# A change to a kernel

A Trainium2 kernel in Tile. Each change is traced through the code before it is run; then its result is given, and at the end why.

## The inputs

From the reference program:

~~~python
D_MODEL = 1024
BATCH = 1
SEQ = 256
DEPTH = 1
HEAD_DIM = 64
ROPE_THETA = 10000.0
RMS_EPS = 1e-6
Q_BLOCK = 128
A_HEADS = 8
A_KV_HEADS = 2
IDX_HEADS = 4
IDX_DIM = 64
TOPK_MAX = 256
B_PATTERNS = ((128, 1), (512, 4), (2048, 16))
B_N_GROUPS = 3
B_HEADS = 8
MEM_LEN = 256
M_HEADS = 4
M_HEAD_DIM = 128
BRANCH_WIDTH = 512
N_BRANCHES = 3
MOE_GROUPS = 4
EXPERTS_PER_GROUP = 4
N_EXPERTS = 16
MOE_TOPK = 2
EXPERT_HIDDEN = 512
IN_SPLITS = (512, 128, 128, 256, 64, 4, 1536, 1536, 1536, 512)
IN_WIDTH = 6212
DEPTH_2 = 2
CHUNK = 64
EPS = 1e-6
A_HEADS_2 = D_MODEL // 128
A_DK = 64
A_DV = 64
B_HEADS_2 = D_MODEL // 128
B_DH = 64
C_DH = 64
C_DV = 2 * C_DH
C_HEADS = D_MODEL // C_DV
N_GROUPS = 4
EXPERTS_PER_GROUP_2 = 8
TOP_K_IN_GROUP = 2
D_EXPERT = D_MODEL // 2
N_EVEN = (DEPTH_2 + 1) // 2
N_ODD = DEPTH_2 // 2
EVEN_IN = sum(_EVEN_COLS)
EVEN_SPLITS = tuple(int(c) for c in np.cumsum(_EVEN_COLS)[:-1])
EVEN_OUT = A_HEADS_2 * A_DV + B_HEADS_2 * B_DH
def setup_inputs(seed=0):
    out = dict(first_inputs(seed))
    for name, value in second_inputs(seed + 1).items():
        if name != "x":
            out[name + "_2"] = value
    return out
def setup_inputs(seed=0):
    import zlib
    import numpy as np
    out = dict(_drawn_inputs(seed))
    spreads = {}
    factors = {'g_mem': 7.676,
     'b_group': 4.673,
     'b_sub': 13.22,
     'hgrn_out_norm_2': 2.913,
     'fox_q_norm_2': 4.097,
     'fox_k_norm_2': 5.473,
     'diff_q_norm_2': 3.128,
     'diff_k_norm_2': 2.743,
     'diff_lambda_q1_2': 49.171,
     'diff_lambda_k1_2': 26.229,
     'diff_subln_2': 3.009,
     'diff_lambda_q2_2': 8.0,
     'diff_lambda_k2_2': 8.0,
     'g_ffn': 3.895}
    for name, (base, spread) in spreads.items():
        noise = np.random.default_rng([zlib.crc32(name.encode()), seed]).standard_normal(out[name].shape)
        drawn = base * np.exp(spread * noise) if base else spread * noise
        out[name] = jnp.asarray(drawn.astype(out[name].dtype))
    for name, factor in factors.items():
        out[name] = (out[name] * factor).astype(out[name].dtype)
    return out
~~~

## The kernel

This version passes the check below. Parts that the changes do not touch are left out, as marked.

~~~python
import math
from contextlib import ExitStack
import numpy as np
import concourse.bass as bass
import concourse.tile as tile
from concourse import mybir
from concourse._compat import with_exitstack
F32 = mybir.dt.float32
F32R = mybir.dt.float32r
I32 = mybir.dt.int32
U32 = mybir.dt.uint32
AF = mybir.ActivationFunctionType
OP = mybir.AluOpType
AX = mybir.AxisListType
PSUM = bass.MemoryType.PSUM
T = 256
D = 1024
EPS = 1e-6
NEG = -1.0e30
TAKEN = -3.0e38
PI = math.pi
STG = 2
CAP1 = 64
CAP2 = 32
LAMBDA_INIT = 0.8 - 0.6 * math.exp(-0.3 * 1)
def _constants():
# ... lines 27 to 34 left out
    cols["caus"] = caus
    chunk = np.zeros((128, 256))
    chunk[:, 128:] = np.where(p[None, :] // 64 <= p[:, None] // 64, 0.0, NEG)
    cols["chunk"] = chunk
    cols["iota1"] = np.broadcast_to(np.arange(1, 65)[None, :], (128, 64))
    cols["iotae"] = np.broadcast_to(np.arange(32)[None, :], (128, 32))
    half = 32
    inv = (10000.0 ** (-np.arange(half) / half)).astype(np.float32)
    pos = np.arange(T, dtype=np.float32)
    ang = (pos[:, None] * inv[None, :]).astype(np.float32)
    c, sn = np.cos(ang.astype(np.float64)), np.sin(ang.astype(np.float64))
    for t in range(2):
        cols["cos%d" % t] = c[t * 128:(t + 1) * 128]
        cols["sin%d" % t] = sn[t * 128:(t + 1) * 128]
        cols["nsin%d" % t] = -sn[t * 128:(t + 1) * 128]
    cols["inv"] = np.broadcast_to(inv[None, :], (128, half))
    cols["end"] = np.zeros((128, 0))
    back = (128 + p)[:, None] - k[None, :]
    m = []
    for w, d in ((128, 1), (512, 4), (2048, 16)):
        ok = (back >= 0) & (back <= w) & (back % d == 0)
        m.append(np.where(ok, 0.0, NEG))
    cols["dil"] = np.concatenate(m, axis=1)
    lev = []
    s, t = p[:, None], p[None, :]
    for m in (64, 32, 16, 8, 4, 2, 1):
        lev.append((s // (2 * m) == t // (2 * m)) & (s % (2 * m) < m) & (t % (2 * m) >= m))
    lev.append(s == t)
    cols["lev"] = np.concatenate([x.astype(np.float64) for x in lev], axis=1)
    off, parts, at = {}, [], 0
    for n, v in cols.items():
        v = np.asarray(v, dtype=np.float32)
        off[n] = (at, v.shape[1])
        parts.append(v)
        at += v.shape[1]
    return np.ascontiguousarray(np.concatenate(parts, axis=1)), off
CONST, COFF = _constants()
def shaped(x, shape, off=0):
    v = x[:shape[0], off:off + int(np.prod(shape[1:]))]
    if len(shape) == 3:
        v = v.rearrange("p (a b) -> p a b", a=shape[1])
    elif len(shape) == 4:
        v = v.rearrange("p (a b c) -> p a b c", a=shape[1], b=shape[2])
    return v
def flat(x):
    return x.rearrange("p a b -> p (a b)") if len(x.shape) == 3 else x
class Ring:
    def __init__(self, core, words, slots=1, dtype=F32, name="ring"):
        self.pieces, self.at = [], 0
        for _ in range(slots):
            x = core.t("w", [128, 4096], name=name, dtype=dtype)
            self.pieces += [x[:, o:o + words] for o in range(0, 4096 - words + 1, words)]
    def get(self, shape):
        x = self.pieces[self.at % len(self.pieces)]
        self.at += 1
        return shaped(x, shape)
def rows_bcast(ap, off, n, parts=128):
    return bass.AP(tensor=ap.tensor, offset=ap.offset + off, ap=[[0, parts], [1, n]])
class Core:
    def __init__(self, ctx, tc, a):
        self.tc, self.nc, self.a = tc, tc.nc, a
        pool = lambda n, **kw: ctx.enter_context(tc.tile_pool(name=n, bufs=1, **kw))
        self.sb = pool("sb")
        self.pp = pool("pp", space=PSUM)
        self.c = {}
        self.cst = a["cst"]
    SB = {"w": (4096, 10), "s2": (512, 7), "s1": (256, 7), "s0": (64, 20), "h": (2048, 1)}
    def t(self, tag, shape, name=None, dtype=F32):
        n = int(np.prod(shape[1:]))
        size, bufs = self.SB[tag]
        assert n <= size, (tag, shape)
        x = self.sb.tile([128, size], dtype, name=name or tag, tag=tag, bufs=bufs)
        return shaped(x, shape)
    PSB = {"mm": (512, 3), "tr": (512, 2), "at": (512, 2), "pv": (512, 1)}
    def ps(self, tag, shape, name=None):
        n = int(np.prod(shape[1:]))
        size, bufs = self.PSB[tag]
        assert n <= size, (tag, shape)
        x = self.pp.tile([128, size], F32, name=name or tag, tag=tag, bufs=bufs)
        return shaped(x, shape)
    def load_const(self, name, dst):
        o, w = COFF[name]
        self.nc.gpsimd.dma_start(dst, self.cst[:, o:o + w])
        self.c[name] = dst
    def wload(self, src, k=8):
        f = src.shape[-1]
        x = self.t("w", [128, k, f], name="w")
        self.nc.sync.dma_start(x, src.rearrange("(p k) f -> p k f", k=k))
        return x
    def rstd(self, ss, n, width=1):
        nc = self.nc
        r = self.t("s0", [128, width], name="rstd")
        nc.scalar.activation(r, ss, AF.Sqrt, bias=self.eps1, scale=1.0 / n)
        nc.vector.reciprocal(r, r)
        return r
    def stats(self, h):
        ss = self.t("s0", [128, 2], name="ss")
        for t in range(2):
            junk = self.work.get([128, D])
            self.nc.scalar.activation(junk, flat(h[t]), AF.Square, accum_out=ss[:, t:t + 1])
        return self.rstd(ss, float(D), 2)
    def tposed(self, src, dst, t, gain=None, engine=0):
        nc = self.nc
        n = src.shape[1]
        for k0 in range(0, n, 4):
            m = min(4, n - k0)
            p = self.ps("tr", [128, m, 128])
            for k in range(m):
                nc.tensor.transpose(p[:, k, :], src[:, k0 + k, :], self.c["ident"])
            d = dst[:, k0:k0 + m, t * 128:(t + 1) * 128]
            if gain is not None:
                nc.vector.tensor_tensor(d, p, gain[:, k0:k0 + m, None].to_broadcast([128, m, 128]), op=OP.mult)
            elif (k0 // 4 + engine) % 2:
                nc.vector.tensor_copy(d, p)
            else:
                nc.scalar.activation(d, p, AF.Copy)
    def split(self, hl, src, at):
        nc = self.nc
        hi, lo = at(hl[0]), at(hl[1])
        nc.scalar.activation(hi, src, AF.Copy)
        nc.vector.tensor_tensor(lo, src, hi.bitcast(F32), op=OP.subtract)
    def pair(self, n, x=None, off=0, name="pair"):
        if x is None:
            x = self.t("w", [128, 4096], name=name, dtype=F32R)
        return [shaped(x, [128, n, T], off), shaped(x, [128, n, T], off + n * T)]
    def tpair(self, src, hl, t, gain=None):
        nc = self.nc
        n = src.shape[1]
        for k0 in range(0, n, 4):
            m = min(4, n - k0)
            p = self.ps("tr", [128, m, 128])
            for k in range(m):
                nc.tensor.transpose(p[:, k, :], src[:, k0 + k, :], self.c["ident"])
            if gain is not None:
                x = self.t("s2", [128, m, 128], name="tg")
                nc.vector.tensor_tensor(x, p, gain[:, k0:k0 + m, None].to_broadcast([128, m, 128]), op=OP.mult)
                p = x
            self.split(hl, p, lambda d: d[:, k0:k0 + m, t * 128:(t + 1) * 128])
    def rows_pair(self, h, gain, name="nT"):
        hl = self.pair(8, name=name)
        for t in range(2):
            self.tpair(h[t], hl, t, gain=gain)
        return hl
    def parts(self, w, j, c0, n):
        hl = [self.stage.get([128, n]) for _ in range(2)]
        self.split(hl, w[:, j, c0:c0 + n], lambda d: d)
        return hl
    def proj(self, xhl, w, n, c0=0):
        k = w.shape[1]
        p = [self.ps("mm", [128, n]) for _ in range(2)]
        for j in range(k):
            wh, wl = self.parts(w, j, c0, n)
            for t in range(2):
                xh, xl = (x[:, j, t * 128:(t + 1) * 128] for x in xhl)
                nc = self.nc
                nc.tensor.matmul(p[t], xh, wh, start=(j == 0), stop=False)
                nc.tensor.matmul(p[t], xl, wh, start=False, stop=False)
                nc.tensor.matmul(p[t], xh, wl, start=False, stop=(j == k - 1))
        return p
    def proj_t(self, xhl, w):
        nc = self.nc
        p = [self.ps("mm", [128, 2, T]) for _ in range(2)]
        for j in range(8):
            wh, wl = self.parts(w, j, 0, 512)
            for c in range(4):
                o = p[c // 2][:, c % 2, :]
                ch, cl = wh[:, c * 128:(c + 1) * 128], wl[:, c * 128:(c + 1) * 128]
                nc.tensor.matmul(o, ch, xhl[0][:, j, :], start=(j == 0 and c % 2 == 0), stop=False, skip_group_check=True)
                nc.tensor.matmul(o, ch, xhl[1][:, j, :], start=False, stop=False, skip_group_check=True)
                nc.tensor.matmul(o, cl, xhl[0][:, j, :], start=False, stop=(j == 7), skip_group_check=True)
        return p
    def rope(self, src, nh, cos, sin, nsin, r=None):
        nc = self.nc
        s3 = src.rearrange("p (h d) -> p h d", d=32)
        s4 = src.rearrange("p (h two d) -> p h two d", two=2, d=32)
        a = self.t("s2", [128, nh * 64], name="ra")
        b = self.t("s2", [128, nh * 64], name="rb")
        b4 = b.rearrange("p (h two d) -> p h two d", two=2, d=32)
        def mul(out, x, w, m):
            w = w[:, None, :].to_broadcast([128, m, 32])
            if r is None:
                nc.vector.tensor_tensor(out, x, w, op=OP.mult)
            else:
                nc.vector.scalar_tensor_tensor(out, x, r, w, op0=OP.mult, op1=OP.mult)
        mul(a.rearrange("p (h d) -> p h d", d=32), s3, cos, 2 * nh)
        mul(b4[:, :, 0, :], s4[:, :, 1, :], nsin, nh)
        mul(b4[:, :, 1, :], s4[:, :, 0, :], sin, nh)
        nc.vector.tensor_tensor(a, a, b, op=OP.add)
        return a
    def transpose_p(self, P, nblk):
        nc = self.nc
# ... lines 226 to 236 left out
    def addmax(self, out, ps, mask, mx, first=TAKEN):
        self.nc.vector.tensor_tensor_reduce(out, ps, mask, 1.0, first, OP.add, OP.max, mx)
    def out_scaled(self, pv, r, dst, H, dh, k):
        m = dh // k
        self.nc.vector.tensor_tensor(
            dst.rearrange("t k (h m) -> t h m k", h=H),
            pv.rearrange("t h (m k) -> t h m k", k=k),
            r[:, :, None, None].to_broadcast([128, H, m, k]), op=OP.mult)
    def mixer1(self, h):
        nc, a = self.nc, self.a
        W = a["w_in"][0]
        self.stage = Ring(self, 512, STG, dtype=F32R, name="stage")
        self.work = Ring(self, 1024, name="work")
        nT = self.rows_pair(h, self.par["g_mix"])
        rs = self.stats(h)
# ... lines 252 to 256 left out
        slot = self.t("w", [128, 4096], name="qkv")
# ... lines 258 to 301 left out
        for dst, c0, src in ((mqT, None, nT), (kmT, 0, memT)):
# ... lines 303 to 309 left out
        for t in range(2):
# ... lines 311 to 316 left out
            for g in range(2):
                ps = self.pair_logits(aqT, akT, t, nk, lambda c: 2 * g + c, lambda c: g)
                P = self.work.get([128, 4, nk])
# ... lines 320 to 327 left out
                PT = self.transpose_p(P.rearrange("p a b -> p (a b)"), 4 * (t + 1))
# ... lines 329 to 340 left out
        for t in range(2):
            y = self.ps("pv", [128, 4, 128], name="pv")
            sm = self.t("s0", [128, 4], name="sm")
            P = self.work.get([128, 4, 256])
            for g in range(2):
                ps = self.ps("at", [128, 2, 256])
# ... lines 347 to 352 left out
                for c in range(2):
                    hh = 2 * g + c
                    nc.scalar.activation(P[:, hh, :], ps[:, c, :], AF.Exp, bias=nm[:, c:c + 1], scale=rq[:, t:t + 1],
                                         accum_out=sm[:, hh:hh + 1])
            PT = self.transpose_p(P.rearrange("p a b -> p (a b)"), 8)
# ... lines 358 to 365 left out
        bkT = self.t("w", [128, 12, T], name="bkT")
        for base, dst in ((1092, bqT), (2628, bkT), (4164, None)):
            for g in range(3):
                p = self.proj(nT, self.wload(W[:, base + g * 512:base + (g + 1) * 512]), 512)
                for t in range(2):
                    if dst is None:
                        nc.scalar.activation(bv[:, t, g * 512:(g + 1) * 512], p[t], AF.Copy, scale=rs[:, t:t + 1])
                    else:
                        self.tposed(blk(self.rope(p[t], 8, *cs(t), rs[:, t:t + 1])), dst[:, 4 * g:4 * g + 4], t)
        for t in range(2):
            nk = 128 * (t + 1)
            mask = dil if t else shaped(dil, [128, 3, 256])[:, :, 128:256]
            sm = self.t("s0", [128, 8], name="sm")
            y = self.ps("pv", [128, 8, 64], name="pv")
            for hh in range(8):
                i = hh % 2
                P = self.work.get([128, 3 * nk])
                mx = self.t("s0", [128, 1], name="mx1")
                for n, gs in enumerate(((0, 1), (2,)) if t else ((0, 1, 2),)):
                    ps = self.ps("at", [128, len(gs) * nk])
                    for x, g in enumerate(gs):
                        nc.tensor.matmul(ps[:, x * nk:(x + 1) * nk],
                                         bqT[i * 64:(i + 1) * 64, 4 * g + hh // 2, t * 128:(t + 1) * 128],
                                         bkT[i * 64:(i + 1) * 64, 4 * g + hh // 2, 0:nk], start=True, stop=True)
                    if t:
                        cols = slice(gs[0] * nk, (gs[-1] + 1) * nk)
                        self.addmax(P[:, cols], ps, mask[:, cols], mx, mx if n else TAKEN)
                    else:
                        g3 = lambda x: x.rearrange("p (g k) -> p g k", g=3)
                        self.addmax(g3(P), g3(ps), mask, mx)
                nc.vector.tensor_scalar(mx, mx, -0.125, None, op0=OP.mult)
                nc.scalar.activation(P, P, AF.Exp, bias=mx, scale=0.125, accum_out=sm[:, hh:hh + 1])
                PT = self.transpose_p(P, 3 * (t + 1))
                for g in range(3):
# ... lines 400 to 410 left out
        for i in (0, 2, 1):
            for nb in range(2):
                c0 = i * D + nb * 512
                bg = self.t("s2", [128, 512], name="bg")
                nc.gpsimd.dma_start(bg, rows_bcast(a["b_gate"], c0, 512))
                p = self.proj(nT, self.wload(a["w_gate"][0][:, c0:c0 + 512]), 512)
                for t in range(2):
                    gt = gate[:, t, nb * 512:(nb + 1) * 512]
                    nc.vector.scalar_tensor_tensor(gt, p[t], rs[:, t:t + 1], bg, op0=OP.mult, op1=OP.add)
                    nc.scalar.activation(gt, gt, AF.Tanh, scale=0.5)
                    nc.vector.tensor_scalar(gt, gt, 0.5, 0.5, op0=OP.mult, op1=OP.add)
            wb = self.wload(a["w_branch"][0, i], k=4)
            if i == 0:
                pr = self.t("w", [128, 4096], name="yhl", dtype=F32R)
            hl = self.pair(4, pr, 2048 * (i % 2))
            self.split(hl, yT[i], lambda d: d)
            for nb in range(2):
                p = self.proj(hl, wb, 512, c0=nb * 512)
                for t in range(2):
                    m = merged[:, t, :, nb * 64:(nb + 1) * 64]
                    p3 = p[t].rearrange("t (p k) -> t k p", k=8)
                    g3 = gate[:, t, nb * 512:(nb + 1) * 512].rearrange("t (p k) -> t k p", k=8)
                    if i == 0:
                        nc.vector.tensor_tensor(m, p3, g3, op=OP.mult)
                    else:
                        x = self.t("s2", [128, 8, 64], name="gx")
                        nc.vector.tensor_tensor(x, p3, g3, op=OP.mult)
                        nc.gpsimd.tensor_tensor(m, m, x, op=OP.add)
        mT = self.pair(8, name="mT")
        for t in range(2):
            self.tpair(merged[:, t], mT, t)
        self.out_proj(mT, a["w_out"][0], h)
    def pair_logits(self, qT, kT, t, nk, qc, kc):
        ps = [self.ps("at", [128, 2, nk]) for _ in range(2)]
        for c in range(2):
            for i in range(2):
                self.nc.tensor.matmul(ps[i][:, c, :], qT[i * 64:(i + 1) * 64, qc(c), t * 128:(t + 1) * 128],
                                      kT[i * 64:(i + 1) * 64, kc(c), 0:nk], start=True, stop=True)
        return ps
    def out_proj(self, xhl, w_ap, h):
        for nb in range(2):
            p = self.proj(xhl, self.wload(w_ap[:, nb * 512:(nb + 1) * 512]), 512)
            for t in range(2):
                s = h[t][:, :, nb * 64:(nb + 1) * 64]
                self.nc.vector.tensor_tensor(s, p[t].rearrange("t (p k) -> t k p", k=8), s, op=OP.add)
    def select_keys(self, iqT, ikT, iw, t, nk, caus):
        nc = self.nc
        ps = self.pair_logits(iqT, ikT, t, nk, lambda c: c, lambda c: 0)
        rl = self.work.get([128, 4, nk])
        for i in range(2):
            nc.scalar.activation(rl[:, 2 * i:2 * i + 2, :], ps[i], AF.Relu, scale=0.0625)
        sc = self.t("s1", [128, nk], name="score")
        order = (0, 2, 1, 3)
        for n, slot in enumerate(order):
            s = rl[:, slot, :]
            wcol = iw[:, t, n:n + 1]
            nc.vector.scalar_tensor_tensor(sc, s, wcol, caus if n == 0 else sc, op0=OP.mult, op1=OP.add)
        for r in range(8):
            v8 = self.t("s0", [128, 8], name="v8")
# ... lines 470 to 473 left out
        nc.vector.tensor_tensor(sel, sel, caus, op=OP.add)
        return sel
    def mixer2(self, h):
        nc, a = self.nc, self.a
        W = a["even_w_in_2"][0]
        self.stage = Ring(self, 512, STG, dtype=F32R, name="stage")
        self.work = Ring(self, 1024, name="work")
        nT = self.rows_pair(h, self.par["g_fm"])
        r1 = self.stats(h)
        gb = self.work.get([128, D])
        nc.gpsimd.dma_start(gb, rows_bcast(a["g_final"], 0, D))
        for t in range(2):
            nc.vector.scalar_tensor_tensor(h[t], h[t], r1[:, t:t + 1], gb.rearrange("t (p k) -> t k p", k=8),
                                           op0=OP.mult, op1=OP.mult)
        rs = self.stats(h)
        nc.vector.tensor_tensor(rs, rs, r1, op=OP.mult)
        lb, om = self.par["lb"], self.par["lbo"]
        rT = self.t("s1", [128, T], name="rT")
        pr = self.ps("tr", [128, T])
        for t in range(2):
            dg = self.t("s1", [128, 128], name="dg")
            nc.vector.tensor_scalar(dg, self.c["ident"], rs[:, t:t + 1], None, op0=OP.mult)
            nc.tensor.matmul(pr[:, t * 128:(t + 1) * 128], self.c["ones"], dg, start=True, stop=True)
        nc.vector.tensor_copy(rT, pr)
        big = self.t("w", [128, 4, 4, T], name="hg")
        cum, kk, qq, fl = big[:, 0], big[:, 1], big[:, 2], big[:, 3]
        p = self.proj_t(nT, self.wload(W[:, 512:1024]))
        rb = rT[:, None, :].to_broadcast([128, 2, T])
        for i in range(2):
            nc.vector.tensor_tensor(fl[:, 2 * i:2 * i + 2, :], p[i], rb, op=OP.mult)
        nc.scalar.activation(fl, fl, AF.Sigmoid)
        for c in range(4):
            nc.vector.tensor_scalar(fl[:, c, :], fl[:, c, :], om[:, c:c + 1], lb[:, c:c + 1], op0=OP.mult, op1=OP.add)
        nc.vector.tensor_scalar(kk, fl, -1.0, 1.0, op0=OP.mult, op1=OP.add)
        nc.scalar.activation(fl, fl, AF.Ln)
        p = self.proj_t(nT, self.wload(W[:, 0:512]))
        for i in range(2):
            nc.vector.tensor_tensor(qq[:, 2 * i:2 * i + 2, :], p[i], rb, op=OP.mult)
        nc.scalar.activation(qq, qq, AF.Silu)
        for c in range(4):
            nc.vector.tensor_tensor_scan(cum[:, c, :], fl[:, c, :], fl[:, c, :], 0.0, op0=OP.add, op1=OP.bypass)
        slot = self.t("w", [128, 4096], name="ST")
        ST = shaped(slot, [128, 8, 3, 128])
        self.load_const("lev", slot[:, 3072:4096])
        lev = shaped(slot, [128, 8, 128], 3072).bitcast(I32)
        for n, m in enumerate((128, 64, 32, 16, 8, 4, 2, 1, 0)):
            if m:
                nb = T // (2 * m)
                A = self.work.get([128, 4, T])
                v = lambda x: x.rearrange("p c (b two m) -> p (c b) two m", two=2, m=m)
                lo, up = slice(0, 1), slice(1, 2)
                mid = v(cum)[:, :, 0, m - 1:m].to_broadcast([128, 4 * nb, m])
                nc.vector.tensor_tensor(v(A)[:, :, 0, :], mid, v(cum)[:, :, 0, :], op=OP.subtract)
                nc.vector.tensor_tensor(v(A)[:, :, 1, :], v(cum)[:, :, 1, :], mid, op=OP.subtract)
                nc.scalar.activation(A, A, AF.Exp)
                nc.vector.tensor_tensor(v(A)[:, :, 0, :], v(A)[:, :, 0, :], v(kk)[:, :, 0, :], op=OP.mult)
                nc.vector.tensor_tensor(v(A)[:, :, 1, :], v(A)[:, :, 1, :], v(qq)[:, :, 1, :], op=OP.mult)
                L, R = A, A
            else:
                L, R = kk, qq
            blocks = ((0, 1, 2),) if m == 128 else ((0, 0, 0), (1, 1, 1))
            for g in range(2):
                for s, t, b in blocks:
                    ps = [self.ps("at", [128, 2, 128]) for _ in range(2)]
                    for c in range(2):
                        for i in range(2):
                            nc.tensor.matmul(ps[i][:, c, :],
                                             L[i * 64:(i + 1) * 64, 2 * g + c, s * 128:(s + 1) * 128],
                                             R[i * 64:(i + 1) * 64, 2 * g + c, t * 128:(t + 1) * 128],
                                             start=True, stop=True)
                    for i in range(2):
                        src = ps[i]
                        dst = ST[:, 4 * g + i:4 * g + 4:2, b, :]
                        if m == 128:
                            nc.vector.tensor_copy(dst, src)
                        elif m == 64:
                            nc.vector.tensor_tensor(dst, src, self.c["lev"][:, 0:128][:, None, :].to_broadcast([128, 2, 128]), op=OP.mult)
                        else:
                            nc.vector.copy_predicated(dst, lev[:, n - 1:n, :].to_broadcast([128, 2, 128]), src)
        slot = self.t("w", [128, 4096], name="oc")
        oc = shaped(slot, [128, 2, 8, 128])
        ai = shaped(slot, [128, 2, 512], 2048)
        sgs = shaped(slot, [128, 2, 512], 3072)
        on = self.par["hgrn_out_norm_2"]
        p = self.proj(nT, self.wload(W[:, 1024:1536]), 512)
        for t in range(2):
            nc.scalar.activation(ai[:, t, :], p[t], AF.Copy, scale=rs[:, t:t + 1])
        p = self.proj(nT, self.wload(W[:, 1536:2048]), 512)
        for t in range(2):
            nc.scalar.activation(sgs[:, t, :], p[t], AF.Silu, scale=rs[:, t:t + 1])
        for t in range(2):
            sg = sgs[:, t, :]
            y = self.ps("pv", [128, 8, 64], name="pv")
            for hh in range(8):
                for s in range(t + 1):
                    b = 2 if s != t else t
                    nc.tensor.matmul(y[:, hh, :], ST[:, hh, b, :], ai[:, s, hh * 64:(hh + 1) * 64],
                                     start=(s == 0), stop=(s == t))
            o = self.t("s2", [128, 8, 64], name="ho")
            r = self.head_rstd(y, 8, 64)
            nc.vector.tensor_tensor(o, y, r[:, :, None].to_broadcast([128, 8, 64]), op=OP.mult)
            nc.vector.tensor_tensor(o, o, on[:, None, :].to_broadcast([128, 8, 64]), op=OP.mult)
            nc.vector.tensor_tensor(oc[:, t, :, 0:64].rearrange("t k (h m) -> t h m k", h=8),
                                    o.rearrange("t h (m k) -> t h m k", k=8),
                                    sg.rearrange("t (h m k) -> t h m k", h=8, k=8), op=OP.mult)
        w_bf = self.wload(W[:, 3584:3592])
        fb = self.par["fb"][0:8, :]
        p = self.proj(nT, w_bf, 8)
        fr = self.t("s0", [128, 2, 8], name="fr")
        pt = self.ps("tr", [8, T])
        for t in range(2):
            nc.vector.tensor_scalar(fr[:, t, :], p[t], rs[:, t:t + 1], None, op0=OP.mult)
            nc.tensor.transpose(pt[:, t * 128:(t + 1) * 128], fr[:, t, :], self.c["ident"])
        p = pt
        z = self.t("s1", [8, T], name="z")
        e = self.t("s1", [8, T], name="e")
        fcum = self.t("s1", [8, T], name="fcum")
        nc.vector.tensor_scalar(z, p, fb, None, op0=OP.add)
        nc.vector.tensor_scalar(e, z, -1.0, None, op0=OP.mult)
        nc.vector.tensor_tensor(e, e, z, op=OP.min)
        nc.scalar.activation(e, e, AF.Exp)
        nc.scalar.activation(e, e, AF.Ln, bias=1.0)
        nc.vector.tensor_scalar(z, z, 0.0, None, op0=OP.min)
        nc.vector.tensor_tensor(z, z, e, op=OP.subtract)
        nc.vector.tensor_tensor_scan(fcum, z, z, 0.0, op0=OP.add, op1=OP.bypass)
        ncum = self.t("s1", [8, T], name="ncum")
        nc.vector.tensor_scalar(ncum, fcum, -1.0, None, op0=OP.mult)
        ct = self.t("s0", [128, 2, 8], name="ct")
        for t in range(2):
            p = self.ps("tr", [128, 8])
            nc.tensor.transpose(p, fcum[:, t * 128:(t + 1) * 128], self.c["ident"][0:8, 0:8])
            nc.vector.tensor_copy(ct[:, t, :], p)
        slot = self.t("w", [128, 4096], name="fox")
        qT = shaped(slot, [128, 4, T])
        kT = shaped(slot, [128, 4, T], 1024)
        vv = shaped(slot, [128, 2, 512], 2048)
        gq, gk = self.par["fox_q_norm_2"], self.par["fox_k_norm_2"]
        for c0, dst, gn in ((2048, qT, gq), (2560, kT, gk), (3072, None, None)):
            p = self.proj(nT, self.wload(W[:, c0:c0 + 512]), 512)
            for t in range(2):
                if dst is None:
                    nc.scalar.activation(vv[:, t, :], p[t], AF.Copy, scale=rs[:, t:t + 1])
                else:
                    x = self.head_norm(p[t], 8, gn, rs[:, t:t + 1])
                    self.tposed(x.rearrange("p (a b) -> p a b", b=128), dst, t)
        for t in range(2):
            nk = 128 * (t + 1)
            caus = self.c["caus"][:, 256 - nk:]
            sm = self.t("s0", [128, 8], name="sm")
            y = self.ps("pv", [128, 8, 64], name="pv")
            for g in range(2):
                ps = [self.ps("at", [128, 2, nk]) for _ in range(2)]
                for c in range(2):
                    for i in range(2):
                        hh = 4 * g + 2 * c + i
                        o = ps[i][:, c, :]
                        nc.tensor.matmul(o, qT[i * 64:(i + 1) * 64, 2 * g + c, t * 128:(t + 1) * 128],
                                         kT[i * 64:(i + 1) * 64, 2 * g + c, 0:nk], start=True, stop=False)
                        nc.tensor.matmul(o, self.c["ident"][0:8, hh:hh + 1].to_broadcast([8, 128]), ncum[:, 0:nk],
                                         start=False, stop=True)
                lg = P = self.work.get([128, 4, nk])
                for c in range(2):
                    for i in range(2):
                        hh = 2 * c + i
                        nc.vector.scalar_tensor_tensor(lg[:, hh, :], ps[i][:, c, :],
                                                       ct[:, t, 4 * g + hh:4 * g + hh + 1], caus,
                                                       op0=OP.add, op1=OP.add)
                nm = self.t("s0", [128, 4], name="nm")
                nc.vector.tensor_reduce(nm, lg, axis=AX.X, op=OP.max, negate=True)
                for hh in range(4):
                    nc.scalar.activation(P[:, hh, :], lg[:, hh, :], AF.Exp, bias=nm[:, hh:hh + 1], scale=1.0,
                                         accum_out=sm[:, 4 * g + hh:4 * g + hh + 1])
                PT = self.transpose_p(P.rearrange("p a b -> p (a b)"), 4 * (t + 1))
                for hh in range(4):
                    for kt in range(t + 1):
                        nc.tensor.matmul(y[:, 4 * g + hh, :], PT[:, hh * (t + 1) + kt, :],
                                         vv[:, kt, (4 * g + hh) * 64:(4 * g + hh + 1) * 64],
                                         start=(kt == 0), stop=(kt == t))
            nc.vector.reciprocal(sm, sm)
            self.out_scaled(y, sm, oc[:, t, :, 64:128], 8, 64, 8)
        oT = self.pair(8, name="oT")
        for t in range(2):
            self.tpair(oc[:, t], oT, t)
        self.out_proj(oT, a["even_w_out_2"][0], h)
    def head_rstd(self, src, H, dh, r=None):
        nc = self.nc
        sq = self.work.get([128, H, dh])
        ss = self.t("s0", [128, H], name="hss")
        nc.scalar.activation(sq, src, AF.Square, scale=1.0 if r is None else r)
        nc.vector.tensor_reduce(ss, sq, axis=AX.X, op=OP.add)
        q = self.rstd(ss, float(dh), H)
        if r is not None:
            nc.vector.tensor_scalar(q, q, r, None, op0=OP.mult)
        return q
    def head_rstd_wide(self, src, H, dh):
        nc = self.nc
        sq = self.work.get([128, H, dh])
        ss = self.t("s0", [128, H], name="hss")
        r = self.t("s0", [128, H], name="rstd")
        nc.vector.tensor_scalar(sq, src, 2.0 ** -32, 2.0 ** 32, op0=OP.mult, op1=OP.min)
        nc.vector.tensor_scalar(sq, sq, -2.0 ** 32, None, op0=OP.max)
        nc.scalar.activation(sq, sq, AF.Square)
        nc.vector.tensor_reduce(ss, sq, axis=AX.X, op=OP.add)
        nc.scalar.activation(r, ss, AF.Sqrt, bias=self.epsb, scale=1.0 / dh)
        nc.vector.reciprocal(r, r)
        nc.vector.tensor_scalar(ss, ss, 2.0 ** 64, 2.0 ** -32, op0=OP.is_lt, op1=OP.mult)
        nc.vector.tensor_tensor(r, r, ss, op=OP.mult)
        return r
    def head_norm(self, p, H, gain, r):
        nc = self.nc
        p3 = p.rearrange("p (h d) -> p h d", h=H)
        q = self.head_rstd(p3, H, 64, r)
        x = self.t("s2", [128, H, 64], name="hn")
        nc.vector.tensor_tensor(x, p3, q[:, :, None].to_broadcast([128, H, 64]), op=OP.mult)
        nc.vector.tensor_tensor(x, x, gain[:, None, :].to_broadcast([128, H, 64]), op=OP.mult)
        return x.rearrange("p h d -> p (h d)")
    def turn_tables(self, pos, out):
        nc = self.nc
# ... lines 692 to 715 left out
    def lam(self, l, out):
        nc = self.nc
        s = self.t("s0", [128, 4], name="lams")
        j = self.t("s0", [128, 64], name="lamj")
        for i in range(2):
            nc.vector.scalar_tensor_tensor(j, l[:, 2 * i, :], 1.0, l[:, 2 * i + 1, :], op0=OP.mult, op1=OP.mult,
                                           accum_out=s[:, i:i + 1])
        nc.scalar.activation(s[:, 0:2], s[:, 0:2], AF.Exp)
        nc.vector.tensor_tensor(s[:, 2:3], s[:, 0:1], s[:, 1:2], op=OP.subtract)
        nc.vector.tensor_scalar(out, s[:, 2:3], LAMBDA_INIT, None, op0=OP.add)
    def lower_bound(self, l, lb, om):
        nc = self.nc
        e = self.t("s0", [128, 2, 4], name="lbe")
        m = self.t("s0", [128, 4], name="lbm")
        nc.vector.tensor_tensor(m, l[:, 0, :], l[:, 1, :], op=OP.max)
        for i in range(2):
            nc.vector.tensor_tensor(e[:, i, :], l[:, i, :], m, op=OP.subtract)
        nc.scalar.activation(e, e, AF.Exp)
        nc.vector.tensor_tensor(m, e[:, 0, :], e[:, 1, :], op=OP.add)
        nc.vector.reciprocal(m, m)
        nc.vector.tensor_tensor(lb, e[:, 0, :], m, op=OP.mult)
        nc.vector.tensor_scalar(om, lb, -1.0, 1.0, op0=OP.mult, op1=OP.add)
    def load_params(self):
        nc, a = self.nc, self.a
        self.par = {}
        x = self.sb.tile([128, 1024], F32, name="par", tag="par", bufs=1)
        at = 0
        def take(name, n):
            nonlocal at
            self.par[name] = x[:, at:at + n]
            at += n
            return self.par[name]
        q = nc.gpsimd
        gains = [("g_mix", a["g_mix"][0]), ("g_mem", a["g_mem"][0]), ("g_e1", a["g_ffn"][0]), ("g_fin", a["g_final"])]
        for l in range(2):
# ... lines 751 to 753 left out
        self.R = {}
        raw = self.t("w", [128, 4096], name="rraw")
        for i, (n, wg, we, ne) in enumerate((("e1", a["w_group"][0], a["w_sub"][0], 4),
                                             ("e2", a["moe_router_group_2"][0], a["moe_router_expert_2"][0], 8),
                                             ("e3", a["moe_router_group_2"][1], a["moe_router_expert_2"][1], 8))):
            E = 4 * ne
# ... lines 760 to 763 left out
            R = self.sb.tile([128, 8, 4 + E], F32, name="R" + n, tag="R" + n, bufs=1)
            nc.gpsimd.tensor_copy(R[:, :, 0:4], rg)
            for g in range(4):
                nc.gpsimd.tensor_copy(R[:, :, 4 + g * ne:4 + (g + 1) * ne], re[:, g])
            self.R[n] = R
        b = take("bias", 20)
# ... lines 770 to 777 left out
        lm = raw[:, 2048:2304].rearrange("p (a b) -> p a b", a=4)
        for i, n in enumerate(("q1", "k1", "q2", "k2")):
            q.dma_start(lm[:, i, :], rows_bcast(a["diff_lambda_%s_2" % n], 0, 64))
        pos = self.sb.tile([128, 2], I32, name="pos", tag="pos", bufs=1)
# ... lines 782 to 789 left out
    def derive_params(self):
        nc = self.nc
        l, lm, pos = self.derive
        P = self.par
        nc.vector.tensor_tensor(P["g_fm"], P["g_fin"], P["g_m2"], op=OP.mult)
        nc.vector.tensor_scalar(P["fox_q_norm_2"], P["fox_q_norm_2"], 0.125, None, op0=OP.mult)
        nc.vector.tensor_scalar(P["diff_subln_2"], P["diff_subln_2"], 1.0 - LAMBDA_INIT, None, op0=OP.mult)
        self.lam(lm, P["lam"])
        self.lower_bound(l, P["lb"], P["lbo"])
        self.turn_tables(pos, self.tabs)
    def mixer3(self, h):
        nc, a = self.nc, self.a
        W = a["odd_w_in_2"][0]
        self.stage = Ring(self, 512, STG, dtype=F32R, name="stage")
        self.work = Ring(self, 1024, name="work")
        nT = self.rows_pair(h, self.par["g_m3"])
        rs = self.stats(h)
        lam = self.par["lam"]
        gq, gk = self.par["diff_q_norm_2"], self.par["diff_k_norm_2"]
        qk = self.t("w", [128, 2, 8, T], name="qk")
        slot = self.t("w", [128, 4096], name="dv")
        vv = shaped(slot, [128, 2, 1024])
        oc = shaped(slot, [128, 2, 8, 128], 2048)
        for x in range(3):
            for nb in range(2):
                p = self.proj(nT, self.wload(W[:, x * 1024 + nb * 512:x * 1024 + (nb + 1) * 512]), 512)
                for t in range(2):
                    if x == 2:
                        nc.scalar.activation(vv[:, t, nb * 512:(nb + 1) * 512], p[t], AF.Copy, scale=rs[:, t:t + 1])
                    else:
                        y = self.head_norm(p[t], 8, gk if x else gq, rs[:, t:t + 1])
# ... lines 821 to 823 left out
        for t in range(2):
# ... lines 825 to 827 left out
            for g in range(2):
                y = self.ps("pv", [128, 4, 128], name="pv")
                for hp in range(2):
                    ps = [self.ps("at", [128, 2, nk]) for _ in range(2)]
# ... lines 832 to 858 left out
                    PT = self.transpose_p(Pd.rearrange("p a b -> p (a b)"), 2 * (t + 1))
# ... lines 860 to 874 left out
    def router(self, h, gain, rs, R, bias, ne):
        nc = self.nc
        E = 4 * ne
        slot = self.t("w", [128, 4096], name="xT")
# ... lines 879 to 926 left out
        ps = self.ps("mm", [128, E], name="cnt")
# ... lines 928 to 930 left out
        nc.vector.tensor_reduce(most, ps, axis=AX.X, op=OP.max)
# ... lines 932 to 947 left out
    def moe(self, h, name, bias, w1, w3, w2, ne, cap):
        nc = self.nc
        E = 4 * ne
        self.work = Ring(self, 1024, name="work")
        gain = self.par["g_" + name]
        rs = self.stats(h)
# ... lines 954 to 966 left out
    def experts(self, src, first, mid, last, gain, rs, comb, posm, w1, w3, w2, E, cap, weights=None):
# ... lines 968 to 970 left out
        for e0 in range(0, E, n):
            up = [self.eload(w, e0, n, 8) for w in (w1, w3)]
            G = self.t("s1", [128, 2, n, cap], name="G")
# ... lines 974 to 1000 left out
            GC = self.t("s1", [128, 2, n, cap], name="GC")
            for t in range(2):
                nc.vector.tensor_tensor(GC[:, t], G[:, t], comb[:, t, e0:e0 + n, None].to_broadcast([128, n, cap]), op=OP.mult)
            GT = self.t("s1", [128, 2, 128], name="GT")
# ... lines 1005 to 1019 left out
            py = [self.ps("at", [128, 512], name="py") for _ in range(2)]
# ... lines 1021 to 1037 left out
    def eload(self, w, e0, n, k):
        f = w.shape[-1]
        m = k // n
        v = w[e0:e0 + n].rearrange("e (p k) f -> p e k f", k=k)
        slots = []
        for q in range(n):
            x = self.t("w", [128, n, m, f], name="w")
            self.nc.sync.dma_start(x, v[:, :, q * m:(q + 1) * m, :])
            slots.append(x)
        return lambda i, j: slots[j // m][:, i, j % m, :]
# ... lines 1048 to 1050 left out
        hh = self.t("h", [128, 2, 8, 128], name="h")
# ... lines 1052 to 1076 left out
    def setup(self):
        nc = self.nc
        self.eps1 = self.sb.tile([128, 1], F32, name="eps1", tag="eps1", bufs=1)
        self.epsb = self.sb.tile([128, 1], F32, name="epsb", tag="epsb", bufs=1)
        self.over = self.sb.tile([128, 1], F32, name="over", tag="over", bufs=1)
# ... lines 1082 to 1085 left out
        x = self.sb.tile([128, n], F32, name="consts", tag="consts", bufs=1)
# ... lines 1087 to 1104 left out
_INS = ['x', 'mem', 'g_mix', 'g_mem', 'w_in', 'w_mem_kv', 'w_gate', 'b_gate', 'w_branch', 'w_out', 'g_ffn', 'w_group',
# ... lines 1106 to 1110 left out
def kernel(**inputs):
# ... lines 1112 to 1115 left out
    for name in _INS + ["cst"]:
        v = np.ascontiguousarray(CONST if name == "cst" else inputs[name])
        arrays["in_%s_dram" % name] = v
        args[name] = nc.dram_tensor("in_%s_dram" % name, v.shape, mybir.dt.from_np(v.dtype), kind="ExternalInput").ap()
    out = nc.dram_tensor("out_0_dram", (1, T, D), F32, kind="ExternalOutput").ap()
# ... lines 1121 to 1125 left out
~~~

## The check

Each version is built for the chip and then run in the instruction-level simulator with its race detector on. The run must end, and the outputs must be finite and agree with the reference within bounds. A version can fail by a data race, a semaphore race, a deadlock, NaN or inf, wrong values, a read of memory that it has not written, or a refusal by the build. The simulator fills memory that was never written with NaN and refuses most reads of bytes that still belong to an earlier tile. Tile gives a tile its slot at its first write; tiles of one tag take their slots in the order in which the code first writes them, while other ready work may be reordered; a deadlock over slots is found when the kernel is built.

## Change 1, to the kernel above

~~~diff
--- before.py
+++ after.py
@@ -56,8 +56,8 @@
         m.append(np.where(ok, 0.0, NEG))
     cols["dil"] = np.concatenate(m, axis=1)
     lev = []
-    s, t = p[:, None], p[None, :]
-    for m in (64, 32, 16, 8, 4, 2, 1):
+    s, t = p[:, None] % 64, p[None, :64]
+    for m in (32, 16, 8, 4, 2, 1):
         lev.append((s // (2 * m) == t // (2 * m)) & (s % (2 * m) < m) & (t % (2 * m) >= m))
     lev.append(s == t)
     cols["lev"] = np.concatenate([x.astype(np.float64) for x in lev], axis=1)
@@ -513,15 +513,17 @@
         for c in range(4):
             nc.vector.tensor_tensor_scan(cum[:, c, :], fl[:, c, :], fl[:, c, :], 0.0, op0=OP.add, op1=OP.bypass)
         slot = self.t("w", [128, 4096], name="ST")
-        ST = shaped(slot, [128, 8, 3, 128])
-        self.load_const("lev", slot[:, 3072:4096])
-        lev = shaped(slot, [128, 8, 128], 3072).bitcast(I32)
-        for n, m in enumerate((128, 64, 32, 16, 8, 4, 2, 1, 0)):
+        SF, S3, S1 = shaped(slot, [128, 8, 2, 128]), shaped(slot, [128, 8, 128], 2048), shaped(slot, [128, 8, 2, 64], 3072)
+        nc.gpsimd.memset(SF[64:128, :, :, 0:64], 0.0)
+        fox = self.t("w", [128, 4096], name="fox")
+        self.load_const("lev", fox[:, 3072:3520])
+        lev = shaped(fox, [128, 7, 64], 3072)
+        levi = lev.bitcast(I32)
+        def level(n, m):
             if m:
                 nb = T // (2 * m)
                 A = self.work.get([128, 4, T])
                 v = lambda x: x.rearrange("p c (b two m) -> p (c b) two m", two=2, m=m)
-                lo, up = slice(0, 1), slice(1, 2)
                 mid = v(cum)[:, :, 0, m - 1:m].to_broadcast([128, 4 * nb, m])
                 nc.vector.tensor_tensor(v(A)[:, :, 0, :], mid, v(cum)[:, :, 0, :], op=OP.subtract)
                 nc.vector.tensor_tensor(v(A)[:, :, 1, :], v(cum)[:, :, 1, :], mid, op=OP.subtract)
@@ -531,44 +533,60 @@
                 L, R = A, A
             else:
                 L, R = kk, qq
-            blocks = ((0, 1, 2),) if m == 128 else ((0, 0, 0), (1, 1, 1))
-            for g in range(2):
-                for s, t, b in blocks:
+            if m == 128:
+                for g in range(2):
                     ps = [self.ps("at", [128, 2, 128]) for _ in range(2)]
                     for c in range(2):
                         for i in range(2):
-                            nc.tensor.matmul(ps[i][:, c, :],
-                                             L[i * 64:(i + 1) * 64, 2 * g + c, s * 128:(s + 1) * 128],
-                                             R[i * 64:(i + 1) * 64, 2 * g + c, t * 128:(t + 1) * 128],
+                            r = slice(i * 64, (i + 1) * 64)
+                            nc.tensor.matmul(ps[i][:, c, :], L[r, 2 * g + c, 0:128], R[r, 2 * g + c, 128:256], start=True, stop=True)
+                    for i in range(2):
+                        nc.scalar.activation(S3[:, 4 * g + i:4 * g + 4:2, :], ps[i], AF.Copy)
+                return
+            ps = [self.ps("at", [128, 4, 2, 64]) for _ in range(2)]
+            for i in range(2):
+                r = slice(i * 64, (i + 1) * 64)
+                for c in range(4):
+                    for b in range(2):
+                        if m == 64:
+                            nc.tensor.matmul(ps[i][0:64, c, b, :], L[r, c, b * 128:b * 128 + 64],
+                                             R[r, c, b * 128 + 64:b * 128 + 128], start=True, stop=True)
+                            continue
+                        for u in range(2):
+                            o = b * 128 + u * 64
+                            nc.tensor.matmul(ps[i][u * 64:(u + 1) * 64, c, b, :], L[r, c, o:o + 64], R[r, c, o:o + 64],
                                              start=True, stop=True)
-                    for i in range(2):
-                        src = ps[i]
-                        dst = ST[:, 4 * g + i:4 * g + 4:2, b, :]
-                        if m == 128:
-                            nc.vector.tensor_copy(dst, src)
-                        elif m == 64:
-                            nc.vector.tensor_tensor(dst, src, self.c["lev"][:, 0:128][:, None, :].to_broadcast([128, 2, 128]), op=OP.mult)
-                        else:
-                            nc.vector.copy_predicated(dst, lev[:, n - 1:n, :].to_broadcast([128, 2, 128]), src)
+            for i in range(2):
+                if m == 64:
+                    nc.scalar.activation(SF[0:64, i:8:2, :, 64:128], ps[i][0:64], AF.Copy)
+                elif m == 32:
+                    nc.vector.tensor_tensor(S1[:, i:8:2], ps[i], lev[:, 0:1, None, :].to_broadcast([128, 4, 2, 64]), op=OP.mult)
+                else:
+                    nc.vector.copy_predicated(S1[:, i:8:2], levi[:, n - 2:n - 1, None, :].to_broadcast([128, 4, 2, 64]), ps[i])
+            if m == 0:
+                nc.scalar.activation(SF[0:64, :, :, 0:64], S1[0:64], AF.Copy)
+                nc.vector.tensor_copy(SF[64:128, :, :, 64:128], S1[64:128])
         slot = self.t("w", [128, 4096], name="oc")
         oc = shaped(slot, [128, 2, 8, 128])
         ai = shaped(slot, [128, 2, 512], 2048)
         sgs = shaped(slot, [128, 2, 512], 3072)
         on = self.par["hgrn_out_norm_2"]
-        p = self.proj(nT, self.wload(W[:, 1024:1536]), 512)
-        for t in range(2):
-            nc.scalar.activation(ai[:, t, :], p[t], AF.Copy, scale=rs[:, t:t + 1])
-        p = self.proj(nT, self.wload(W[:, 1536:2048]), 512)
-        for t in range(2):
-            nc.scalar.activation(sgs[:, t, :], p[t], AF.Silu, scale=rs[:, t:t + 1])
-        for t in range(2):
+        def value():
+            p = self.proj(nT, self.wload(W[:, 1024:1536]), 512)
+            for t in range(2):
+                nc.scalar.activation(ai[:, t, :], p[t], AF.Copy, scale=rs[:, t:t + 1])
+        def outgate():
+            p = self.proj(nT, self.wload(W[:, 1536:2048]), 512)
+            for t in range(2):
+                nc.scalar.activation(sgs[:, t, :], p[t], AF.Silu, scale=rs[:, t:t + 1])
+        def hgrn_out(t):
             sg = sgs[:, t, :]
             y = self.ps("pv", [128, 8, 64], name="pv")
             for hh in range(8):
-                for s in range(t + 1):
-                    b = 2 if s != t else t
-                    nc.tensor.matmul(y[:, hh, :], ST[:, hh, b, :], ai[:, s, hh * 64:(hh + 1) * 64],
-                                     start=(s == 0), stop=(s == t))
+                v = ai[:, :, hh * 64:(hh + 1) * 64]
+                if t:
+                    nc.tensor.matmul(y[:, hh, :], S3[:, hh, :], v[:, 0, :], start=True, stop=False)
+                nc.tensor.matmul(y[:, hh, :], SF[:, hh, t, :], v[:, t, :], start=not t, stop=True)
             o = self.t("s2", [128, 8, 64], name="ho")
             r = self.head_rstd(y, 8, 64)
             nc.vector.tensor_tensor(o, y, r[:, :, None].to_broadcast([128, 8, 64]), op=OP.mult)
@@ -603,12 +621,11 @@
             p = self.ps("tr", [128, 8])
             nc.tensor.transpose(p, fcum[:, t * 128:(t + 1) * 128], self.c["ident"][0:8, 0:8])
             nc.vector.tensor_copy(ct[:, t, :], p)
-        slot = self.t("w", [128, 4096], name="fox")
-        qT = shaped(slot, [128, 4, T])
-        kT = shaped(slot, [128, 4, T], 1024)
-        vv = shaped(slot, [128, 2, 512], 2048)
+        qT = shaped(fox, [128, 4, T])
+        kT = shaped(fox, [128, 4, T], 1024)
+        vv = shaped(fox, [128, 2, 512], 2048)
         gq, gk = self.par["fox_q_norm_2"], self.par["fox_k_norm_2"]
-        for c0, dst, gn in ((2048, qT, gq), (2560, kT, gk), (3072, None, None)):
+        def fox_proj(c0, dst, gn):
             p = self.proj(nT, self.wload(W[:, c0:c0 + 512]), 512)
             for t in range(2):
                 if dst is None:
@@ -616,7 +633,7 @@
                 else:
                     x = self.head_norm(p[t], 8, gn, rs[:, t:t + 1])
                     self.tposed(x.rearrange("p (a b) -> p a b", b=128), dst, t)
-        for t in range(2):
+        def fox_att(t):
             nk = 128 * (t + 1)
             caus = self.c["caus"][:, 256 - nk:]
             sm = self.t("s0", [128, 8], name="sm")
@@ -651,6 +668,24 @@
                                          start=(kt == 0), stop=(kt == t))
             nc.vector.reciprocal(sm, sm)
             self.out_scaled(y, sm, oc[:, t, :, 64:128], 8, 64, 8)
+        levels = list(enumerate((128, 64, 32, 16, 8, 4, 2, 1, 0)))
+        level(*levels[0])
+        fox_proj(2048, qT, gq)
+        level(*levels[1])
+        level(*levels[2])
+        fox_proj(2560, kT, gk)
+        level(*levels[3])
+        level(*levels[4])
+        fox_proj(3072, None, None)
+        level(*levels[5])
+        level(*levels[6])
+        value()
+        level(*levels[7])
+        level(*levels[8])
+        outgate()
+        for t in range(2):
+            hgrn_out(t)
+            fox_att(t)
         oT = self.pair(8, name="oT")
         for t in range(2):
             self.tpair(oc[:, t], oT, t)
~~~

### Trace

1. Hunks in order.
- `_constants`: `lev` becomes seven [128, 64] masks (m = 32…1, then the diagonal), 448 columns.
- The ST slot is cut into `SF` (0:2048), `S3` (2048:3072), `S1` (3072:4096); a GpSimd memset is added; `fox` is created earlier and holds `lev` at 3072:3520; the level loop becomes `level(n, m)`.
- New matmuls go into "at" tiles, some at PSUM partitions 64:128; new ScalarE and VectorE evacuations follow.
- `value`, `outgate`, `hgrn_out` become closures; the `y` groups use `S3`, `SF`.
- `qT`, `kT`, `vv` become views of `fox`; `fox_proj`, `fox_att` become closures.
- The call order is new, so the `fr`…`ct` block runs first and the `work` ring, "w", "s0", "s1", "pv" are used in another order.

2. Does the constant fit? 7 × 64 = 448 = 3520 − 3072. `vv` ends at 2048 + 1024 = 3072, so no view of `fox` overlaps `lev`. Index `n - 2`: m = 32 is n = 2, mask 0, matching `lev[:, 0:1]`; m = 16 is n = 3, mask 1; m = 0 is n = 8, mask 6, the diagonal. With `s = p % 64`, partitions 64:128 carry the same mask, which the u = 1 block needs. `setup` is partly left out; `cols["end"]` precedes `lev`, so the earlier offsets do not move.

3. Is all of `SF` written before `hgrn_out` reads `SF[:, hh, t, :]`? Rows 0:64, columns 64:128 come from m = 64 (i = 0, 1 cover eight heads). Rows 64:128, columns 0:64 come from the memset. Both diagonal quarters come from `S1` at m = 0. `S1` is fully written at m = 32 from `ps[i]`, whose 4 × 2 × 2 matmuls fill 128 partitions × 512 columns. At m = 64 only `ps[i][0:64]` is written and only that is read. `S3` is filled by g = 0, 1 and i = 0, 1: heads 0,2 / 1,3 / 4,6 / 5,7. Coverage is complete.

4. Do values match the old scheme? Head index is 2c + i, as `i:8:2` gives; the old code had 4g + i + 2c with chunk 2g + c, the same map. At m = 64, b = 1, L takes tokens 128:192 (lower half, times `kk`) and R takes 192:256 (upper half, times `qq`): exactly the entries the old m = 64 mask kept. For m ≤ 32 a block of 2m lies inside one 64-block, so the diagonal blocks hold every kept pair. The m = 32 product can hold unwanted entries, but lower halves use exp(mid − cum) and upper exp(cum − mid); `cum` sums logarithms of gates at most 1 and so falls, both exponents are ≤ 0, and finite × 0 = 0.

5. PSUM banks. `ps[i]` is 4 × 2 × 64 = 512 fp32, one bank. The Trainium skill, "PSUM — Partial Sum Buffer", warns that different row tiles must not write one bank together, while column tiles may. Rows i·64 go only to `ps[i]`; u changes the column tile alone, at start partitions 0 and 64. Every such matmul has `start=True, stop=True`, so cleared bits cost nothing. In `hgrn_out(1)` each head's group (`S3` start, `SF` stop) closes before the next head starts; at t = 0 `start=not t` is True.

6. Operand legality. The m = 32 `tensor_tensor` and `copy_predicated` each have one PSUM input; patterns have three free dims. The final copies keep source and destination on equal partitions (0:64, 64:128). The memset target is SBUF, which GpSimd may write. `SF[64:128, :, :, 0:64]` overlaps no other write, and Tile orders it before the matmul that reads it.

7. The `work` ring: four pieces of 1024, handed out in turn inside one tile. `stats` takes 0, 1; `gb` 2; `stats` 3, 0. Then level 128 takes 1; `fox_proj` q takes 2, 3 (`sq`); levels 64 and 32 take 0, 1; k takes 2, 3; levels 16, 8 take 0, 1; 4, 2 take 2, 3; level 1 takes 0; level 0 takes none. Each `A` has its last read inside its own `level` call, before any later `get`. In the tail `hgrn_out`'s `sq` is dead before `fox_att` begins; the gets inside `transpose_p` are left out, and its call stands within an unaltered `fox_att` body.

8. "w" slots, 10. Live at the peak: stage × 2, work, `nT`, `hg`, ST, `fox`, `oc` (first written by `value`) = 8, plus the `wload` tile = 9. `oT` is first written after `fox_att(1)`, when `hg`, ST and `fox` have no readers left; then its `wload`. The old code peaked at stage × 2, work, `nT`, `oc`, `fox`, weights, plus `hg`/ST earlier, about 8. Nine fits. First-write order: ST memset, `lev` DMA, `w_bf`, weights; each waits at most for a slot whose readers come earlier in the code. Whether any "w" tile survives from setup (`raw`) or `moe` is in lines left out; `raw` is read by `derive_params` through `lm`, whose call site is not printed.

9. "s0" slots, 20. Long-lived: `rs`, `r1` (until `rs` is scaled), and now `ct`, from before the levels until `fox_att(1)`. Between them come `hss`/`rstd` pairs: 4 per q/k `fox_proj`, each dead after its `head_norm`; then `sm`, `nm`. Slots come from a free pool, so `ct` holds one while the others recycle; the live count stays far below 20.

10. "s1" slots, 7. `rT`, two `dg`, `z`, `e`, `fcum`, `ncum` make seven; only `ncum` lives on, and no later call in the mixer asks for "s1". "s2": `hn`, `ho` are short-lived.

11. "at" (2) and "pv" (1). Each `level` takes both "at" banks and its evacuations need only `lev`, loaded before. `fox_proj` between levels uses "mm" and "tr". "pv" order: `hgrn_out(0)`, `fox_att(0)`, `hgrn_out(1)`, `fox_att(1)`; each `y` is released by reads that depend on nothing later in the code, so no cycle forms.

12. Names. Closures read `slot` nowhere after rebinding; `p`, `r`, `v` are local. `ai` is written by `value()`, `sgs` by `outgate()`, both before `hgrn_out`; `qT`, `kT`, `vv`, `ct`, `ncum` before `fox_att`. `self.c["lev"]` is no longer read.

13. Weighing. No fault follows from the printed lines. The riskiest new access is `SF[:, hh, t, :]` read whole by the matmul; `nc.gpsimd.memset(SF[64:128, :, :, 0:64], 0.0)` with the two m = 0 copies closes it. Residual doubt lies in "w" pressure at 9 of 10 and the four-dimensional broadcast mask of `copy_predicated`. The version should pass.

Verdict before the run: it passes the check (chance of passing: 77 in 100).

### Result

The version passed the check.

## Why change 1 passed

A near version failed with a data race:

~~~text
PsumBankConflict: PSUM bank conflict (core 0): PE WRITE(pv_5474) and the earlier PE WRITE(pv_5474) both use PSUM bank 7, partitions 64-95, and nothing orders them: the earlier instruction is PE instruction #3151 and engine PE is only synchronized with PE instructions through #3133. PSUM collision: two Tensor Engine matmuls from different row tiles (stationary operands at SBUF partitions 64 and 0, tiling mode 64x64) write the same PSUM bank quadrant (partitions 64-127 and 64-127) without ordering. The PE array runs different row tiles of one tiling mode concurrently; on trn2 this is NRT error 1004 (PSUM_COLLISION) at 4 or more fp32 columns per matmul and silently wrong sums at 1-2 columns.
[cut]
~~~

From that version to this one (the hunks that bear on the fault; one other is left out):

~~~diff
--- before.py
+++ after.py
@@ -514,7 +514,9 @@
             nc.vector.tensor_tensor_scan(cum[:, c, :], fl[:, c, :], fl[:, c, :], 0.0, op0=OP.add, op1=OP.bypass)
         slot = self.t("w", [128, 4096], name="ST")
-        S1, S2, S3 = shaped(slot, [128, 8, 2, 64]), shaped(slot, [128, 8, 2, 64], 1024), shaped(slot, [128, 8, 128], 2048)
-        self.load_const("lev", slot[:, 3072:3520])
-        lev = shaped(slot, [128, 7, 64], 3072)
+        SF, S3, S1 = shaped(slot, [128, 8, 2, 128]), shaped(slot, [128, 8, 128], 2048), shaped(slot, [128, 8, 2, 64], 3072)
+        nc.gpsimd.memset(SF[64:128, :, :, 0:64], 0.0)
+        fox = self.t("w", [128, 4096], name="fox")
+        self.load_const("lev", fox[:, 3072:3520])
+        lev = shaped(fox, [128, 7, 64], 3072)
         levi = lev.bitcast(I32)
         def level(n, m):
@@ -557,9 +559,12 @@
             for i in range(2):
                 if m == 64:
-                    nc.scalar.activation(S2[0:64, i:8:2], ps[i][0:64], AF.Copy)
+                    nc.scalar.activation(SF[0:64, i:8:2, :, 64:128], ps[i][0:64], AF.Copy)
                 elif m == 32:
                     nc.vector.tensor_tensor(S1[:, i:8:2], ps[i], lev[:, 0:1, None, :].to_broadcast([128, 4, 2, 64]), op=OP.mult)
                 else:
                     nc.vector.copy_predicated(S1[:, i:8:2], levi[:, n - 2:n - 1, None, :].to_broadcast([128, 4, 2, 64]), ps[i])
+            if m == 0:
+                nc.scalar.activation(SF[0:64, :, :, 0:64], S1[0:64], AF.Copy)
+                nc.vector.tensor_copy(SF[64:128, :, :, 64:128], S1[64:128])
         slot = self.t("w", [128, 4096], name="oc")
         oc = shaped(slot, [128, 2, 8, 128])
@@ -580,10 +585,7 @@
             for hh in range(8):
                 v = ai[:, :, hh * 64:(hh + 1) * 64]
-                lo, up = slice(0, 64), slice(64, 128)
                 if t:
-                    nc.tensor.matmul(y[:, hh, :], S3[:, hh, :], v[:, 0, :], start=True, stop=False, skip_group_check=True)
-                nc.tensor.matmul(y[lo, hh, :], S1[lo, hh, t, :], v[lo, t, :], start=not t, stop=True, skip_group_check=True)
-                nc.tensor.matmul(y[up, hh, :], S1[up, hh, t, :], v[up, t, :], start=not t, stop=False, skip_group_check=True)
-                nc.tensor.matmul(y[up, hh, :], S2[lo, hh, t, :], v[lo, t, :], start=False, stop=True, skip_group_check=True)
+                    nc.tensor.matmul(y[:, hh, :], S3[:, hh, :], v[:, 0, :], start=True, stop=False)
+                nc.tensor.matmul(y[:, hh, :], SF[:, hh, t, :], v[:, t, :], start=not t, stop=True)
             o = self.t("s2", [128, 8, 64], name="ho")
             r = self.head_rstd(y, 8, 64)
~~~

The exposed place is `hgrn_out`, where all eight heads write `y`, 8 × 64 = 512 fp32, one "pv" bank. The rule is in the Trainium skill, "PSUM — Partial Sum Buffer", and in the message: matmuls from different row tiles of one tiling mode must not write one bank quadrant unordered.

The near version wrote `y[up, hh, :]` from `S1[up, hh, t, :]` (stationary at partition 64), then from `S2[lo, hh, t, :]` (partition 0). The message quotes no code, but in the printed lines only these two write partitions 64-127 of a "pv" tile in 64x64 tiling from partitions 64 and 0. At 64 columns each, the message's case is error 1004.

Here those matmuls are gone. `nc.tensor.matmul(y[:, hh, :], SF[:, hh, t, :], v[:, t, :], start=not t, stop=True)` contracts over all 128 partitions, as does the `S3` matmul and as `ST` did before, so `y` has a single row tile. `SF` is complete through the m = 64 copy, the two `m == 0` copies and `nc.gpsimd.memset(SF[64:128, :, :, 0:64], 0.0)`. The 64-row matmuls in `level` keep each row tile in its own `ps[i]`.

The message calls 64-127 a quadrant, while the skill's quadrant is 32 partitions, like the message's 64-95. The skill's AWS quotation bars the whole bank, which `level` and `hgrn_out` also respect here. A chip run: not run.

The trace in hindsight. The forecast was right. Steps 3 and 5 decided it: `SF` is fully written, and each row tile in `level` has its own `ps[i]`. Step 5 tested `y` for accumulation flags only and never applied the row-tile rule there, which is the risk the near version exposed.

Step 8 is false in "about 8" for the old peak: stage × 2, work, `nT`, `oc`, `fox` and weights make 7, as do the same with ST in place of `fox` earlier; in code order the phases with `hg` make 6.

Step 13 is incomplete where it says that the memset and the two m = 0 copies close the read of `SF`: rows 0:64, columns 64:128 need the m = 64 copies too, as step 3 has it. Step 1 is wrong to list "s1" among the tags used in another order, since its printed first writes keep theirs. The 4 of step 9 are tiles, which is two `hss`/`rstd` pairs per q/k `fox_proj`.

The pass settles, for build and simulator, the "w" slots and the broadcast mask of `copy_predicated`. Steps 2, 7, 8 and 10 rested on left-out lines (`setup`, `transpose_p`, the life of `raw`).

To carry over. When a change splits a 128-row matmul into 64-row pieces, or merges such pieces, list for every PSUM tile the start partition of each stationary operand that writes it, the output accumulator included. Different row tiles of one tiling mode must not write one PSUM bank quadrant unordered; separate PSUM tiles, or packing the pieces into one fully written 128-row operand, avoid that.
